# A change to a kernel

A Trainium2 kernel in raw Bass. Each change is traced through the code before it is run; then its result is given, and at the end why.

## The inputs

From the reference program:

~~~python
D_MODEL = 1024
BATCH = 1
SEQ = 256
DEPTH = 2
N_A_LAYERS = DEPTH // 2
N_B_LAYERS = DEPTH - N_A_LAYERS
PLE_DIM = 256
D_FF = 2816
EPS = 1e-6
N_SUBNORMS = 8
MLSTM_HEADS = 4
MLSTM_DV = D_MODEL // MLSTM_HEADS
MLSTM_DK = MLSTM_DV // 2
MLSTM_CHUNK = 128
MLSTM_QK_W = MLSTM_HEADS * MLSTM_DK
MLSTM_IN = 2 * MLSTM_QK_W + 2 * D_MODEL + 2 * MLSTM_HEADS
DIFF_HEAD_DIM = 64
DIFF_HEADS = D_MODEL // (2 * DIFF_HEAD_DIM)
Q_BLOCK = 128
DEPTH_2 = 1
D_CONV = D_MODEL
CONV_WIDTH = 3
N_HEADS = 16
HEAD_DIM = 64
D_ATTN = N_HEADS * HEAD_DIM
ATTN_PATTERNS = ((128, 1), (512, 4), (2048, 16))
QB = 128
IN_COLS = 4 * D_CONV + 4 * D_ATTN + 2 * D_MODEL
_drawn_inputs = setup_inputs
def setup_inputs(seed=0):
    out = dict(first_inputs(seed))
    for name, value in second_inputs(seed + 1).items():
        if name != "x":
            out[name + "_2"] = value
    return out
def setup_inputs(seed=0):
    import zlib
    import numpy as np
    out = dict(_drawn_inputs(seed))
    spreads = {}
    factors = {'norm_g_2': 8.0, 'b_merge_2': 42.401, 'final_g_2': 7.35, 'w_out_attn_2': 3.569}
    for name, (base, spread) in spreads.items():
        noise = np.random.default_rng([zlib.crc32(name.encode()), seed]).standard_normal(out[name].shape)
        drawn = base * np.exp(spread * noise) if base else spread * noise
        out[name] = jnp.asarray(drawn.astype(out[name].dtype))
    for name, factor in factors.items():
        out[name] = (out[name] * factor).astype(out[name].dtype)
    return out
~~~

## The kernel

This version passes the check below. Parts that the changes do not touch are left out, as marked.

~~~python
import math
from contextlib import ExitStack
import numpy as np
import concourse.bass as bass
from concourse import mybir
F32 = mybir.dt.float32
F32R = mybir.dt.float32r
BF16 = mybir.dt.bfloat16
I32 = mybir.dt.int32
ALU = mybir.AluOpType
ACT = mybir.ActivationFunctionType
AX = mybir.AxisListType.X
P = 128
TILES = 2
D = 1024
# ... lines 16 to 27 left out
PART = 512
# ... lines 29 to 32 left out
MH, MDK, MDV = 4, 128, 256
DH = 8
LAM0 = 0.8 - 0.6 * math.exp(-0.3)
AH, AD = 16, 64
LCOLS = 3 * P
FFN_SLOTS = 3 * NIT
_N = dict(F0=FFN_SLOTS, MI=12, MO=4, F1=FFN_SLOTS, P0=5, KV=8, F2=FFN_SLOTS, DQ=4, DO=4,
          F3=FFN_SLOTS, P1=5, HI=40, HC=4, HA=4, HO=4)
S = {}
_at = 0
for _k, _v in _N.items():
    S[_k] = _at
    _at += _v
TOTAL = _at
T = {k: i for i, k in enumerate(("F0", "MI", "MO", "F1", "P0", "KV", "F2", "DQ", "DO", "F3", "P1",
                                 "HI", "HC", "HA", "HO"))}
PRE = dict(F0=0, MI=1, F1=2, P0=3, KV=4, F2=4, DQ=5, F3=6, P1=7, HI=8)
# ... lines 50 to 52 left out
GAIN = dict(F0=0, MI=16, F1=32, P0=48, F2=64, DQ=80, F3=96, P1=112, KV=128, HI=136)
CONVW = 144
T_FACTOR = dict(MO=ZS, DO=ZS * (1.0 - LAM0))
H_ORDER = [8, 9, 10, 11, 12, 13, 0, 4, 1, 5, 6, 2, 7, 3, 14, 15, 16, 17, 18, 19]
H_UNIT_NO = {0: 0, 1: 2, 2: 4, 3: 6, 7: 8, 9: 10, 11: 12, 13: 14}
H_PLACE = {0: 0, 1: 1, 2: 0, 3: 1, 6: 0, 7: 0, 8: 1, 9: 1, 10: 0, 11: 0, 12: 1, 13: 1, 14: 0, 15: 1}
H_S_FREE = {2: 1, 3: 3, 6: 5, 8: 7, 10: 9, 12: 11, 14: 13, 15: 15}
H_CONVOLVE = {(9, 0): 0, (9, 1): 1, (10, 0): 2, (10, 1): 3, (11, 0): 4, (12, 0): 5, (12, 1): 6, (13, 0): 7}
# ... lines 61 to 66 stand in the diff
    if j == 2 * PRE["DQ"] and not t:
        return 2 * j - 1
    return 2 * j + t
# ... lines 70 to 84 left out
def program(nc, A, out):
    ctx = ExitStack()
    with ctx:
        def sb(name, shape, dt=F32):
            return ctx.enter_context(nc.sbuf_tensor(name, shape, dt))
        def sem(name):
            return ctx.enter_context(nc.semaphore(name))
        w_raw = sb("w_raw", [P, NRAW, SLOT])
        w_hi = sb("w_hi", [P, NSPL, SLOT], F32R)
# ... lines 94 to 103 stand in the diff
        squares = sb("squares", [P, D], BF16)
        ident = sb("ident", [P, P])
        causal = sb("causal", [P, LCOLS])
        upto = sb("upto", [P, P])
        ones = sb("ones", [P, P])
        last_row = sb("last_row", [P, P])
        gcol = sb("gcol", [P, 168])
        ssq = sb("ssq", [P, 40])
        meansq = sb("meansq", [P, 40])
        zed = sb("zed", [P, 40])
        nt_ = sb("nt_", [P, 16])
        rstd = sb("rstd", [P, 20])
        f_ssq = sb("f_ssq", [P, 4])
        f_stat = sb("f_stat", [P, 8])
        wg_raw = sb("wg_raw", [P, KT, 8])
        wg_hi = sb("wg_hi", [P, KT, 8], F32R)
        wg_lo = sb("wg_lo", [P, KT, 8], F32R)
        rel = sb("rel", [P, LCOLS])
        times = sb("times", [P, LCOLS])
        ARENA = 13856
        arena = sb("arena", [P, ARENA])
        def area(at, *shape):
            n = int(np.prod(shape))
            assert at + n <= ARENA, (at, shape)
            v = arena[:, at:at + n]
            if len(shape) == 2:
                v = v.rearrange("p (a b) -> p a b", a=shape[0])
            if len(shape) == 3:
                v = v.rearrange("p (a b c) -> p a b c", a=shape[0], b=shape[1])
            return v
# ... lines 134 to 172 left out
        h_v = area(0, TILES, D)
        h_kT = area(2048, 8, 256)
        h_qT = area(4096, 8, 256)
        h_o = area(4096, 8, TILES, P)
        h_s = area(6144, 2, TILES, 512)
# ... lines 178 to 187 stand in the diff
        h_m = area(6144, TILES, D)
        f_gain = area(8192, D)
# ... lines 190 to 194 left out
        iota_i = arena[:, 8448:8448 + LCOLS].bitcast(I32)
        iand_i = arena[:, 8832:8832 + 2 * LCOLS].bitcast(I32)
        build = area(9600, 4, LCOLS)
        bg_bc = sb("bg_bc", [P, 8])
        warm_rows = arena[:, 11776:12032].bitcast(BF16)
        acc = ctx.enter_context(nc.psum_tensor("acc", [P, TILES, D], F32))
        gu = ctx.enter_context(nc.psum_tensor("gu", [P, TILES, 512], F32))
        tb = ctx.enter_context(nc.psum_tensor("tb", [P, 2, 512], F32))
# ... lines 203 to 220 left out
        dve_link = sem("dve_link")
# ... lines 222 to 226 left out
        ht_lo_ready = sem("ht_lo_ready")
# ... lines 228 to 259 left out
        def tok(t):
            return slice(t * P, (t + 1) * P)
# ... lines 262 to 284 left out
        def h_rows(n):
            return (hT_hi, hT_lo) if n % 2 else (hE_hi, hE_lo)
# ... lines 287 to 339 left out
        h_pl_ready = sem("h_pl_ready")
        h_scores = sem("h_scores")
# ... lines 342 to 349 stand in the diff
        h_conv = sem("h_conv")
        h_z_ready = sem("h_z_ready")
# ... lines 352 to 359 left out
        def _(sp):
            def small_loads():
                sp.dma_start(rows2[0:8], A["kv_norm"].rearrange("(k c) -> k c", c=P)).then_inc(rows2_landed, 16)
                sp.dma_start(rows2[8:16], A["norm_g_2"][0].rearrange("(k c) -> k c", c=P)
                             ).then_inc(rows2_landed, 16)
                sp.dma_start(rows2[16:40], A["conv_w_2"][0].rearrange("w (k c) -> (w k) c", c=P)
                             ).then_inc(rows2_landed, 16)
                sp.dma_start(p_nat, A["p"][0, 0].rearrange("(t p) c -> p t c", p=P)).then_inc(p_landed, 16)
                sp.dma_start(bg_bc[:], A["mlstm_b_gates"].broadcast_to([P, 8])).then_inc(wg_landed, 16)
                sp.dma_start(wg_raw[:], A["mlstm_w_in"][0].rearrange("(k p) c -> p k c", p=P)[:, :, 3072:3080]
                             ).then_inc(wg_landed, 16)
            def load(slot, halves):
                if slot.turn is None and slot.s == 1:
                    sp.wait_ge(x_landed[0], 16)
                    sp.dma_start(x[:, 1, :], A["x"][0, tok(1), :]).then_inc(x_landed[1], 16)
                if slot.turn is None and slot.s == 2:
                    sp.wait_ge(raw_landed[0], 32)
                if slot.turn is None and slot.s == NRAW:
                    small_loads()
                if slot.turn is None and slot.s == NRAW + 1:
                    sp.dma_start(gain_bc, A["norm_g"][0, 1].rearrange("(o d) -> o d", o=1).broadcast_to([P, D])
                                 ).then_inc(gain_landed, 16)
                if slot.turn is not None or slot.s >= NRAW:
                    sp.wait_ge(lo_ready, slot.count(-NRAW))
                for view, src in halves:
                    sp.dma_start(view, src).then_inc(raw_landed[slot.raw], 16)
            def ffn(name, w_in, w_out):
# ... lines 387 to 401 left out
                with sp.Fori(0, (NIT - 3) // 2) as i:
# ... lines 403 to 407 left out
                a = At(s0 + FFN_SLOTS - 4)
                up(NIT - 1, a, 0)
# ... lines 410 to 416 stand in the diff
                    order = [(c, j) for j in range(2) for c in cols]
                for i, (col, j) in enumerate(order):
                    slot = At(s0 + i)
# ... lines 420 to 425 stand in the diff
                src = w_proj.rearrange("(f p) c -> p f c", p=P)
                load(slot, [(dst[:, f, :], src[:, f, :]) for f in range(2)])
                linear(S[name] + 1, w_gate, (0, 512))
            both = (0, 512)
            ffn("F0", A["w_ffn_in"][0, 0], A["w_ffn_out"][0, 0])
            linear(S["MI"], A["mlstm_w_in"][0], [512 * c for c in range(6)])
            linear(S["MO"], A["mlstm_w_out"][0], both)
            ffn("F1", A["w_ffn_in"][0, 1], A["w_ffn_out"][0, 1])
            ple("P0", A["w_ple_proj"][0], A["w_ple_gate"][0])
            linear(S["KV"], A["w_kv"], [512 * c for c in range(4)])
            ffn("F2", A["w_ffn_in"][1, 0], A["w_ffn_out"][1, 0])
            linear(S["DQ"], A["diff_w_q"][0], both)
# ... lines 438 to 444 stand in the diff
            for t in range(TILES):
                sp.wait_ge(out_ready, t + 1)
                sp.dma_start(out[0, tok(t), 0:512], f_out[:, t, 0:512]).then_inc(out_landed, 16)
                sp.wait_ge(out_half_ready, t + 1)
                sp.dma_start(out[0, tok(t), 512:1024], f_out[:, t, 512:1024]).then_inc(out_landed, 16)
            sp.wait_ge(out_landed, 32 * TILES)
        @block.gpsimd
        def _(pool):
            pool.iota(iota_i[:, 0:P], pattern=[[-1, P]], base=256, channel_multiplier=1).then_inc(iota_ready, 1)
            pool.iota(iota_i[:, P:LCOLS], pattern=[[-1, 2 * P]], base=256 + P,
                      channel_multiplier=1).then_inc(iota_ready, 1)
            pool.memset(ident[:], 0.0).then_inc(ident_ready, 1)
            pool.wait_ge(ident_ready, 1)
            pool.affine_select(out=ident[:], in_=ident[:], compare_op=ALU.not_equal, fill=1.0, base=0,
# ... lines 459 to 466 left out
            pool.affine_select(out=causal[:, P:LCOLS], in_=causal[:, P:LCOLS], compare_op=ALU.is_ge, fill=FAR,
# ... lines 468 to 472 left out
            def subtract(slot):
                pool.wait_ge(hi_ready, slot.count())
                for part in range(SLOT // PART):
                    cols = slice(PART * part, PART * part + PART)
                    ins = pool.tensor_tensor(w_lo[:, slot.spl, cols], w_raw[:, slot.raw, cols],
                                             w_hi[:, slot.spl, cols].bitcast(F32), ALU.subtract)
                ins.then_inc(lo_ready, 1)
            pool.wait_ge(lo_ready, 1)
            subtract(At(1))
            pool.wait_ge(lo_ready, 3)
            for s in range(3, NSPL):
                subtract(At(s))
            pool.wait_ge(wg_split, 1)
            pool.tensor_tensor(wg_lo[:], wg_raw[:], wg_hi[:].bitcast(F32), ALU.subtract).then_inc(wg_split, 1)
            with pool.Fori(0, TOTAL // NSPL - 1) as i:
                for j in range(NSPL):
                    subtract(At(NSPL + j, i))
            for s in range(TOTAL - TOTAL % NSPL, TOTAL):
                subtract(At(s))
        @block.scalar
        def _(act):
# ... lines 494 to 498 left out
            def round_hi(slot):
# ... lines 500 to 502 left out
                nc.scalar.copy(w_hi[:, slot.spl, :], w_raw[:, slot.raw, :]).then_inc(hi_ready, 1)
# ... lines 504 to 506 left out
            def load_gain(row):
                act.dma_start(gain_bc, row.rearrange("(o d) -> o d", o=1).broadcast_to([P, D])
# ... lines 509 to 521 left out
            def t_hi(q, t, halves=(0, 1)):
                for half in halves:
# ... lines 524 to 526 left out
                    if q in GAIN:
                        act.wait_ge(t_scaled, scaled_units(u))
                        nc.scalar.copy(hi, b).then_inc(t_hi_ready, 1)
# ... lines 530 to 535 left out
                    else:
                        nc.scalar.copy(hi, b).then_inc(t_hi_ready, 1)
            def boundary(following, post_sum, between=lambda: None, late=lambda: None):
# ... lines 539 to 549 left out
                if following in ("KV", "HI"):
# ... lines 551 to 562 left out
            def ffn(name, following):
# ... lines 564 to 567 left out
                def iteration(n, a, has_down):
# ... lines 569 to 585 left out
                    if n < NIT - 1:
                        silu(1)
                        if n == 0 and name == "F0":
                            ahead(a)
                            ahead(b)
                            act.wait_ge(wg_landed, 32)
                            nc.scalar.copy(wg_hi[:], wg_raw[:]).then_inc(wg_split, 1)
# ... lines 593 to 599 stand in the diff
                        return
                    def hidden_hi(t):
                        act.wait_ge(ht_in_psum, turned_count(f, n, t))
                        nc.scalar.copy((hT_hi, xT_hi)[t][:, 0:2, tok(t)],
# ... lines 604 to 612 left out
                def skewed_two():
                    def silu(n, t):
# ... lines 615 to 618 left out
                            act.wait_ge(rstd_ready, 2 * m + t + 1)
                        nc.scalar.activation(sg[:, n, :], gu[:, n, 0:CH], ACT.Silu,
# ... lines 621 to 627 stand in the diff
                    ahead(At(s0 + 1))
                    silu(1, 0)
# ... lines 630 to 643 left out
                def by_rows(n, i, a):
# ... lines 645 to 651 left out
                    for j in range(2):
                        act.wait_ge(h_ready, i * 4 + (2 * NIT * f + 2 * n + j + 1))
                        nc.scalar.copy(h_rows(n)[0][:, j, :], up_rows(j)[:, 0:2 * P]).then_inc(row_hi_ready, 1)
# ... lines 655 to 658 left out
            def p_hi(layer):
                act.wait_ge(pt_in_psum, layer + 1)
                nc.scalar.copy(pT_hi[:], (acc[:, 1, 0:512], tb[:, 1, :])[layer].rearrange("p (k c) -> p k c", k=2)
# ... lines 662 to 687 left out
            def mlstm():
# ... lines 689 to 722 left out
                nc.scalar.copy(m_C.rearrange("p (a b) -> p a b", a=2), gu[:]).then_inc(m_state_ready, 1)
# ... lines 724 to 727 left out
                def turned_p(t):
                    act.wait_ge(m_pt_in_psum, t + 1)
                    nc.scalar.copy(m_PT[t], tb[:, t, :]).then_inc(m_pt_ready, 1)
# ... lines 731 to 756 left out
            def diff():
                m, s0 = PRE["DQ"], S["DQ"]
                def evacuate(t, half):
                    act.wait_ge(rstd_ready, 2 * m + t + 1)
                    act.wait_ge((tile0_used, slot_used)[t], s0 + 2 * half + 2)
                    cols = slice(512 * half, 512 * half + 512)
# ... lines 763 to 781 left out
                def turned(i):
# ... lines 783 to 785 left out
                    nc.scalar.copy(difT[:, i % 2, :], tb[:, 1, 0:256]).then_inc(d_dt_ready, 1)
# ... lines 787 to 798 left out
                load_gain(A["norm_g"][1, 3])
# ... lines 800 to 846 left out
            def hybrid():
                m, s0 = PRE["HI"], S["HI"]
                def r(t):
                    return rstd[:, 2 * m + t:2 * m + t + 1]
                def step(k):
                    h = k
                    if h < AH:
                        act.wait_ge(h_negmax, h + 1)
                        at = 0
                        for t in range(TILES):
                            e = h_sc[:, h % 2, at:at + P * (t + 1)]
# ... lines 858 to 869 stand in the diff
                        w = H_UNIT_NO[c] + t
                        act.wait_ge(h_pl_in_psum, w + 1)
                        nc.scalar.copy(dst[:, :, tok(t)], tb[:, 1, :].rearrange("p (k c) -> p k c", k=4)
                                       ).then_inc(h_pl_ready, 1)
                steps = 0
                for c in range(20):
                    for j in range(2):
                        if 2 * c + j >= 2 and c < 18:
# ... lines 878 to 884 stand in the diff
                        act.wait_ge(rstd_ready, 2 * m + 2)
                        for t in range(TILES):
# ... lines 887 to 890 left out
                    if c == 15:
                        act.wait_ge(h_conv, 8)
                        act.dma_start(h_bm, A["b_merge_2"].broadcast_to([P, 2 * D])).then_inc(h_bm_landed, 16)
# ... lines 894 to 901 left out
                for t in range(TILES):
                    act.wait_ge((tile0_used, slot_used)[t], S["HC"])
                    act.wait_ge(h_z_ready, 4)
                    for half in range(2):
                        nc.scalar.copy(xT_hi[:, 4 * half:4 * half + 4, tok(t)],
# ... lines 907 to 912 left out
                act.dma_start(f_gain, A["final_g_2"].rearrange("(o d) -> o d", o=1).broadcast_to([P, D])
# ... lines 914 to 926 left out
                for t in range(TILES):
                    for half in range(2):
                        cols = slice(512 * half, 512 * half + 512)
                        act.wait_ge(x_ready, x_count(8, t, half))
                        nc.scalar.activation(squares[:, cols], x[:, t, cols], ACT.Square,
# ... lines 932 to 937 left out
            def first_hi(part):
                act.wait_ge(raw_landed[0], At(0).raw_count())
                cols = slice(512 * part, 512 * part + 512)
                nc.scalar.copy(w_hi[:, 0, cols], w_raw[:, 0, cols]
                               ).then_inc(first_hi_part if part < 3 else hi_ready, 1)
            act.dma_start(x[:, 0, :], A["x"][0, tok(0), :]).then_inc(x_landed[0], 16)
            act.dma_start(rows1, A["norm_g"].rearrange("l n (k c) -> (l n k) c", c=P)).then_inc(rows1_landed, 16)
# ... lines 945 to 971 left out
            act.dma_start(p_nat, A["p"][1, 0].rearrange("(t p) c -> p t c", p=P)).then_inc(p_landed, 16)
            act.dma_start(lamv, A["diff_lambda"][0].rearrange("(o a) d -> o (a d)", o=1).broadcast_to([P, 256])
                          ).then_inc(d_landed, 16)
            act.dma_start(subln, A["diff_subln"].rearrange("o d -> d o")).then_inc(d_landed, 16)
# ... lines 976 to 999 left out
        def _(dve):
# ... lines 1001 to 1006 left out
            def rsqrt_steps(sums, mean, z, tmp, inv_n, root=None):
                link(v.tensor_scalar(mean, sums, inv_n, EPS, ALU.mult, ALU.add))
                link(v.tensor_scalar(z.bitcast(I32), mean.bitcast(I32), -0.5, MAGIC, ALU.mult, ALU.add))
                for c in (3.0, 12.0, 768.0):
# ... lines 1011 to 1013 left out
                    else:
                        link(v.tensor_tensor(tmp, z, mean, ALU.mult))
                        link(v.tensor_tensor(tmp, tmp, z, ALU.mult))
                        to = z if root is None or c < 768.0 else root
# ... lines 1018 to 1025 left out
            def t_units(q, t, halves=(0, 1), amid=None):
# ... lines 1027 to 1031 left out
                def low(u):
                    half = u % 2
                    dve.wait_ge(t_hi_ready, u + 1)
                    to = (slice(4 * half, 4 * half + 4), tok(t))
# ... lines 1036 to 1041 left out
                    else:
                        v.tensor_tensor(xT_lo[:, to[0], to[1]], b, hi, ALU.subtract).then_inc(t_lo_ready, 1)
# ... lines 1044 to 1057 left out
            def boundary(name, gain_no, weight, last_slot, following, before=None, between=None):
                n = POST[name]
                dve.wait_ge(gain_landed, 16 * gain_no)
                for t in range(TILES):
# ... lines 1062 to 1067 left out
                    for half in range(2):
                        cols = slice(512 * half, 512 * half + 512)
# ... lines 1070 to 1073 left out
                        y = acc[:, t, cols]
                        link(v.scalar_tensor_tensor(y, y, zed[:, i:i + 1], gain_bc[:, cols], ALU.mult, ALU.mult))
                        v.scalar_tensor_tensor(x[:, t, cols], y, weight * ZS, x[:, t, cols],
# ... lines 1077 to 1082 left out
                    elif t and following in ("KV", "HI"):
# ... lines 1084 to 1092 left out
            def ffn(name, gain_no, following):
# ... lines 1094 to 1097 left out
                def by_rows(n, i):
# ... lines 1099 to 1117 left out
                    for j in range(2):
                        dve.wait_ge(row_hi_ready, i * 4 + row_count(f, n, 2, j))
                        ins = v.tensor_tensor(lo[:, j, :], up_rows(j)[:, 0:2 * P], hi[:, j, :].bitcast(F32), ALU.subtract)
                    ins.then_inc(ht_lo_ready, 1)
                def iteration(n):
# ... lines 1123 to 1139 left out
                        hidden(0)
                    if n < NIT - 1:
# ... lines 1142 to 1149 stand in the diff
                        v.tensor_tensor((hT_lo, xT_lo)[t][:, 0:2, tok(t)],
                                        tb[:, t, 0:2 * P].rearrange("p (k c) -> p k c", k=2),
                                        (hT_hi, xT_hi)[t][:, 0:2, tok(t)].bitcast(F32), ALU.subtract
                                        ).then_inc(ht_lo_ready, 1)
# ... lines 1154 to 1156 left out
                def skewed_two():
                    def hidden(n, t):
                        dve.wait_ge(silu_ready, 2 * NIT * f + 2 * t + n + 1)
                        v.scalar_tensor_tensor((hs, hs_next)[n][:, t, :], gu[:, n, CH:2 * CH],
                                               rstd[:, 2 * m + t:2 * m + t + 1], sg[:, n, :], ALU.mult, ALU.mult
# ... lines 1162 to 1169 stand in the diff
                    t_units(name, 1, amid=first_hidden)
                    hidden(1, 0)
# ... lines 1172 to 1189 left out
            def p_lo(layer):
                dve.wait_ge(pt_hi_ready, layer + 1)
                v.tensor_tensor(pT_lo[:], (acc[:, 1, 0:512], tb[:, 1, :])[layer].rearrange("p (k c) -> p k c", k=2),
                                pT_hi[:].bitcast(F32), ALU.subtract).then_inc(pt_lo_ready, 1)
# ... lines 1194 to 1199 left out
            def mlstm():
# ... lines 1201 to 1225 left out
                v.scalar_tensor_tensor(m_lf.rearrange("p (t h) -> p t h", t=2), f, 0.0,
                                       m_l.rearrange("p (t h) -> p t h", t=2), ALU.min, ALU.subtract
# ... lines 1228 to 1230 left out
                link(v.tensor_tensor(m_a.rearrange("p (t h) -> p t h", t=2), li,
                                     m_b.rearrange("p (t h) -> p t h", t=2), ALU.subtract))
                def diag(t):
                    v.tensor_tensor(m_diag.rearrange("p (h c) -> p h c", h=MH),
                                    ident[:].unsqueeze(1).broadcast_to([P, MH, P]),
                                    m_a[:, 4 * t:4 * t + 4].unsqueeze(2).broadcast_to([P, MH, P]),
# ... lines 1237 to 1258 left out
                v.tensor_tensor(m_exp0[:, 4:8], m_a[:, 0:4], m_lrow[:, 4:8], ALU.subtract).then_inc(m_exps, 1)
# ... lines 1260 to 1263 left out
                v.tensor_tensor(m_exp1[:, 4:8], m_prev, m_mx[:, 4:8], ALU.subtract).then_inc(m_exps, 1)
# ... lines 1265 to 1294 left out
                v.reciprocal(m_rden, m_den).then_inc(m_rden_ready, 1)
# ... lines 1296 to 1302 left out
                def gate_gain(c, t):
                    dve.wait_ge(m_o_gate, 2 * (c - 4) + t + 1)
                    cols = slice(512 * (c - 4), 512 * (c - 4) + 512)
# ... lines 1306 to 1311 left out
                for t in range(TILES):
# ... lines 1313 to 1320 left out
                    for h in range(MH):
                        cols = slice(MDV * h, MDV * h + MDV)
# ... lines 1323 to 1331 left out
            def diff():
# ... lines 1333 to 1371 left out
                def normed(t, half):
                    c = 32 + 8 * t + 4 * half
                    cols = slice(512 * half, 512 * half + 512)
                    v.tensor_tensor(qn[:, t, cols].rearrange("p (h c) -> p h c", h=4),
                                    acc[:, t, cols].rearrange("p (h c) -> p h c", h=4),
                                    hstat[:, c:c + 4].unsqueeze(2).broadcast_to([P, 4, P]), ALU.mult
                                    ).then_inc(d_y_ready, 1)
                def lam():
                    dve.wait_ge(d_lamexp, 1)
                    link(v.tensor_scalar(lamp[:, 5:6], lamp[:, 3:4], lamp[:, 2:3], -LAM0, ALU.subtract, ALU.add))
# ... lines 1382 to 1423 left out
            def hybrid():
                m, s0 = PRE["HI"], S["HI"]
# ... lines 1426 to 1430 left out
                def step(k):
                    h = k
# ... lines 1433 to 1439 stand in the diff
                        v.tensor_reduce(st[:, 2:3], s[:, 0:P], AX, ALU.min)
                        v.tensor_reduce(st[:, 3:4], s[:, P:LCOLS], AX, ALU.min).then_inc(h_negmax, 1)
                    h = k - 1
                    if 0 <= h < AH:
                        dve.wait_ge(h_exped, h + 1)
                        s = h_sc[:, h % 2, :]
                        v.tensor_tensor_reduce(s[:, 0:P], s[:, 0:P], times[:, 0:P], 1.0, 0.0, ALU.mult, ALU.add,
# ... lines 1447 to 1460 stand in the diff
                        dve.wait_ge((tile0_used, slot_used)[t], s0 + 2 * c + 2)
                        if c in H_S_FREE:
                            dve.wait_ge(h_pl_in_psum, H_S_FREE[c] + t)
                        s = h_s[:, H_PLACE[c], t, :] if c in H_PLACE else None
                        if c < 2:
                            ins = v.tensor_scalar(s, bank(c, t), r(t), float(AD) ** -0.5, ALU.mult, ALU.mult)
                        elif c < 4 or c in (6, 8):
                            ins = v.tensor_scalar(s, bank(c, t), r(t), None, ALU.mult)
                        elif c < 6:
                            ins = v.tensor_scalar(h_v[:, t, 512 * (c - 4):512 * (c - 4) + 512], bank(c, t), r(t),
# ... lines 1471 to 1499 left out
                steps = 0
                for c in range(18):
# ... lines 1502 to 1508 stand in the diff
                            convolve(H_CONVOLVE[c, j])
                    if c < 10 or c in (11, 13):
                        take(c)
                    elif c in (14, 15):
                        dve.wait_ge(h_o_ready, AH)
                        for t in range(TILES):
                            dve.wait_ge(h_silu, H_SILU[c] - 1 + t)
                            o = h_o[:, 4 * (c - 14):4 * (c - 14) + 4, t, :]
                            v.tensor_tensor(o, o, h_s[:, H_PLACE[c], t, :].rearrange("p (k c) -> p k c", k=4),
                                            ALU.mult).then_inc(h_gated, 1)
# ... lines 1519 to 1521 left out
                for t in range(TILES):
                    gate_before_sigmoid(18, t)
                    gate_before_sigmoid(19, t)
                    for half in range(2):
                        dve.wait_ge(t_hi_ready, 4 * T["HC"] + 2 * t + half + 1)
                        at = (slice(4 * half, 4 * half + 4), tok(t))
                        v.tensor_tensor(xT_lo[:, at[0], at[1]], h_zT[:, at[0], at[1]],
                                        xT_hi[:, at[0], at[1]].bitcast(F32), ALU.subtract).then_inc(t_lo_ready, 1)
                dve.wait_ge(h_sig, 4)
                for t in range(TILES):
                    dve.wait_ge((tile0_used, slot_used)[t], S["HC"] + 4)
                    for half, src in enumerate((gu, tb)):
                        cols = slice(512 * half, 512 * half + 512)
                        ins = v.tensor_tensor(h_m[:, t, cols], src[:, t, :], h_gc[:, t, cols], ALU.mult)
# ... lines 1536 to 1544 left out
                for t in range(TILES):
                    z, tmp, mean, part = (f_stat[:, 4 * t + i:4 * t + i + 1] for i in range(4))
                    for half, src in enumerate((gu, tb)):
                        cols = slice(512 * half, 512 * half + 512)
                        dve.wait_ge((tile0_used, slot_used)[t], S["HO"] + 2 * half + 2)
                        v.tensor_tensor(x[:, t, cols], src[:, t, :], x[:, t, cols], ALU.add
                                        ).then_inc(x_ready, 1)
                        dve.wait_ge(x_ready, x_count(8, t, half))
                        v.scalar_tensor_tensor(f_out[:, t, cols], x[:, t, cols], ZS, f_gain[:, cols],
# ... lines 1554 to 1560 left out
                    for c in (3.0, 12.0, 768.0):
                        link(v.tensor_scalar(tmp, z, mean, z, ALU.mult, ALU.mult))
                        ins = v.tensor_scalar(z, tmp, c, z, ALU.subtract, ALU.mult)
# ... lines 1564 to 1569 left out
            def build_tables():
                dve.wait_ge(iota_ready, 2)
                fdist, m4, m16 = (build[:, i, :] for i in range(3))
                v.tensor_scalar(iand_i[:, 0:LCOLS], iota_i, 3, None, ALU.bitwise_and)
                v.tensor_scalar(iand_i[:, LCOLS:2 * LCOLS], iota_i, 15, None, ALU.bitwise_and)
                link(v.tensor_scalar(fdist, iota_i, -256.0, None, ALU.add))
                v.tensor_scalar(m4, iand_i[:, 0:LCOLS], 0.0, None, ALU.is_equal)
                link(v.tensor_scalar(m16, iand_i[:, LCOLS:2 * LCOLS], 0.0, None, ALU.is_equal))
# ... lines 1578 to 1581 left out
                link(v.tensor_tensor(rel[:], m4, fdist, ALU.subtract))
# ... lines 1583 to 1587 left out
            def first_lo():
                for part in range(4):
                    cols = slice(512 * part, 512 * part + 512)
# ... lines 1591 to 1641 left out
        def _(pe):
            mm = nc.tensor.matmul
# ... lines 1644 to 1739 left out
            def ffn(name, following):
                f, s0 = FFN_NO[name], S[name]
                def gate_up_rows(n, i, a):
                    for half in range(2):
                        slot = a.plus(half)
                        pe.wait_ge(lo_ready, slot.count())
                        for part, pair_of in enumerate((gate_rows, up_rows)):
                            if half == 0 and part == 0:
                                pe.wait_ge(h_ready, i * 4 + (2 * NIT * f + 2 * n))
                            if half == 0 and part == 1:
                                pe.wait_ge(ht_lo_ready, i * 2 + ht_count(f, n - 1))
# ... lines 1751 to 1767 left out
                def down_n(n, turn, slot):
                    pe.wait_ge(ht_lo_ready, ht_count(f, n) if turn is None else turn * 2 + ht_count(f, n))
# ... lines 1770 to 1845 left out
                pe.wait_ge(ht_lo_ready, ht_count(f, n - 1))
# ... lines 1847 to 1849 left out
                pe.wait_ge(ht_lo_ready, ht_count(f, n, 0))
# ... lines 1851 to 1854 left out
                down_tile(a.plus(3), xT_hi, xT_lo, 1, False, True, amid=lambda: t_of_x(following, 0, (0,)),
                          low=lambda: pe.wait_ge(ht_lo_ready, ht_count(f, n, 1)))
# ... lines 1857 to 1881 left out
            def mlstm():
# ... lines 1883 to 1904 left out
                def cumulate():
                    pe.wait_ge(m_logf, 1)
                    mm(tb[:, 1, 16:24], upto[:], m_lf, start=True, stop=True).then_inc(m_cum, 1)
                chunk(2, {0: turn_gates, 3: cumulate})
                def spread(t):
# ... lines 1910 to 1912 left out
                    mm(tb[:, 0, :], ones[:], m_diag, start=True, stop=True).then_inc(m_spread, 1)
                chunk(3, {0: lambda: spread(0)})
                pe.wait_ge(m_last_rhs, 1)
                mm(tb[:, 1, 24:32], last_row[:], m_last, start=True, stop=True).then_inc(m_last_in_psum, 1)
# ... lines 1917 to 2129 left out
            def hybrid():
                s0 = S["HI"]
                def step(k):
                    h = k
                    if h < AH and h % 2 == 0:
                        if h == 0:
# ... lines 2136 to 2170 stand in the diff
                    w = H_UNIT_NO[c] + t
                    if 0 < w <= 12:
# ... lines 2173 to 2175 left out
                    for k in range(4):
                        ins = nc.tensor.transpose(tb[:, 1, tok(k)], h_s[:, H_PLACE[c], t, tok(k)], ident[:])
                    ins.then_inc(h_pl_in_psum, 1)
                by_tile(s0, 4, "HI", acc_outs, (lambda: t_of_x("HI", 1, (0,)), None), lambda: t_of_x("HI", 1, (1,)))
                steps = 0
                for c in range(2, 18):
# ... lines 2182 to 2185 left out
                    for j in range(2):
                        for t in range(TILES):
# ... lines 2188 to 2194 stand in the diff
                    for i in range(4):
                        if i == 0:
# ... lines 2197 to 2209 left out
                pe.wait_ge(h_o_ready, AH)
# ... lines 2211 to 2214 left out
            def turn_gains(part):
                if part == 1:
                    pe.wait_ge(rows1_landed, 16)
                    nc.tensor.transpose(acc[:, 0, 0:P], rows1, ident[:]).then_inc(gcol_in_psum, 1)
                else:
                    pe.wait_ge(rows2_landed, 16 * 3)
                    nc.tensor.transpose(acc[:, 0, 512:552], rows2[0:40], ident[0:40, 0:40]
                                        ).then_inc(gcol_in_psum, 1)
            def keep_warm(count):
                for _ in range(count):
                    mm(gu[:, 1, :], warm_rows[:, 0:P], warm_rows, start=True, stop=True)
# ... lines 2226 to 2236 left out
            def turn_keys(t):
                pe.wait_ge(kv_copied, 4)
                for w in (2 * t, 2 * t + 1):
                    if t:
                        pe.wait_ge(kt_ready, w - 1)
                    for k in range(4):
                        ins = nc.tensor.transpose(acc[:, w % 2, tok(k)], kn[:, t, tok(4 * (w % 2) + k)], ident[:])
# ... lines 2244 to 2282 left out
~~~

## The check

Each version is built for the chip and then run in the instruction-level simulator with its race detector on. The run must end, and the outputs must be finite and agree with the reference within bounds. A version can fail by a data race, a semaphore race, a deadlock, NaN or inf, wrong values, a read of memory that it has not written, or a refusal by the build. The simulator fills memory that was never written with NaN and refuses most reads of bytes that still belong to an earlier tile.

## Change 1, to the kernel above

~~~diff
--- before.py
+++ after.py
@@ -61,6 +61,8 @@
 H_UNITS_AT = {(2, 0): 0, (2, 1): 1, (3, 0): 2, (4, 0): 3, (8, 1): 7, (10, 1): 9, (12, 1): 11, (14, 1): 13}
 H_EVAC = {**{c: 2 * c + 2 for c in range(10)}, 11: 22, 13: 24}
 H_SILU = {10: 2, 12: 4, 14: 6, 15: 8}
+H_TURN_SLOT = 19
+H_STEPS = 16 + 5
 def sum_no(j, t):
     if j == 2 * POST["F2"] + 1 and t:
         return 2 * j + 2
@@ -94,10 +96,8 @@
         w_lo = sb("w_lo", [P, NSPL, SLOT], F32R)
         xT = sb("xT", [P, KT, 2, TILES * P], F32R)
         xT_hi, xT_lo = xT[:, :, 0, :], xT[:, :, 1, :]
-        hT_hi = sb("hT_hi", [P, 2, TILES * P], F32R)
-        hT_lo = sb("hT_lo", [P, 2, TILES * P], F32R)
-        hE_hi = sb("hE_hi", [P, 2, TILES * P], F32R)
-        hE_lo = sb("hE_lo", [P, 2, TILES * P], F32R)
+        hidden_T = sb("hidden_T", [P, 4, 2, TILES * P], F32R)
+        hT_hi, hT_lo, hE_hi, hE_lo = (hidden_T[:, i] for i in range(4))
         pT_hi = sb("pT_hi", [P, 2, TILES * P], F32R)
         pT_lo = sb("pT_lo", [P, 2, TILES * P], F32R)
         x = sb("x_res", [P, TILES, D])
@@ -178,10 +178,14 @@
         h_uT = area(8192, 8, 256)
         h_zT = area(10240, 8, 256)
         h_sc = area(12288, 2, LCOLS)
-        h_pT = area(13056, 2, LCOLS)
+        h_pb = area(13056, 4, 2 * 3 * 32)
+        h_pT = hidden_T[:].rearrange("p f k c -> p (f k c)").bitcast(F32)[:, 0:4 * LCOLS].rearrange(
+            "p (w i n) -> p w i n", w=2, i=6)
+        h_bounce = [nc.dram_tensor(f"h_bounce{w}", (4, P, 2 * LCOLS // 4), F32, kind="Internal").ap()
+                    for w in range(2)]
         h_mx = area(13824, 2, 4)
         h_den = area(13832, 4, 2)
-        h_rden = area(13840, 4, 2)
+        h_rden = area(13840, 8, 2)
         h_gc = area(0, TILES, D)
         h_ga = area(2048, TILES, D)
         h_bm = area(8192, 2 * D)
@@ -342,8 +346,9 @@
         h_negmax = sem("h_negmax")
         h_exped = sem("h_exped")
         h_p_ready = sem("h_p_ready")
-        h_pt_in_psum = sem("h_pt_in_psum")
-        h_pt_ready = sem("h_pt_ready")
+        h_blocks_turned = sem("h_blocks_turned")
+        h_bounced = sem("h_bounced")
+        h_pt_landed = sem("h_pt_landed")
         h_pv_in_psum = sem("h_pv_in_psum")
         h_o_ready = sem("h_o_ready")
         h_silu = sem("h_silu")
@@ -410,7 +415,20 @@
                 up(NIT - 1, a.plus(1), 1)
                 down(NIT - 2, a.plus(2))
                 down(NIT - 1, a.plus(3))
-            def linear(s0, w, cols, halves_first=False):
+            def turn_heads(m):
+                sp.wait_ge(h_blocks_turned, 2 * m + 2)
+                if m:
+                    sp.wait_ge(h_pt_landed, 64 * m)
+                for i in range(4):
+                    sp.dma_start(h_bounce[m % 2][i].rearrange("(j b) n -> b j n", j=4), h_pb[32 * i:32 * i + 32]
+                                 ).then_inc(h_bounced, 16)
+                if m >= 2:
+                    sp.wait_ge(h_pv_in_psum, 2 * m - 2)
+                sp.wait_ge(h_bounced, 64 * (m + 1))
+                for i in range(4):
+                    sp.dma_start(h_pT[:, m % 2, :, 32 * i:32 * i + 32],
+                                 h_bounce[m % 2][i].rearrange("c (n a) -> c n a", a=32)).then_inc(h_pt_landed, 16)
+            def linear(s0, w, cols, halves_first=False, after={}):
                 src = w.rearrange("(k p) c -> p k c", p=P)
                 order = [(c, j) for c in cols for j in range(2)]
                 if halves_first:
@@ -420,6 +438,8 @@
                     dst = w_raw[:, slot.raw, :].rearrange("p (k c) -> p k c", k=4)
                     load(slot, [(dst[:, 2 * k:2 * k + 2, :],
                                  src[:, 4 * j + 2 * k:4 * j + 2 * k + 2, col:col + 512]) for k in range(2)])
+                    if i in after:
+                        turn_heads(after[i])
             def ple(name, w_proj, w_gate):
                 slot = At(S[name])
                 dst = w_raw[:, slot.raw, :].rearrange("p (f c) -> p f c", f=2)
@@ -438,7 +458,8 @@
             linear(S["DO"], A["diff_w_out"][0], both, halves_first=True)
             ffn("F3", A["w_ffn_in"][1, 1], A["w_ffn_out"][1, 1])
             ple("P1", A["w_ple_proj"][1], A["w_ple_gate"][1])
-            linear(S["HI"], A["w_in_2"][0], [512 * c for c in H_ORDER])
+            linear(S["HI"], A["w_in_2"][0], [512 * c for c in H_ORDER],
+                   after={H_TURN_SLOT + 2 * m: m for m in range(AH // 2)})
             linear(S["HC"], A["w_out_conv_2"][0], both)
             linear(S["HA"], A["w_out_attn_2"][0], both)
             linear(S["HO"], A["w_o_2"][0], both)
@@ -593,7 +614,7 @@
                         if has_down and name != "F0":
                             ahead(a.plus(2))
                         act.wait_ge(ht_in_psum, turned_count(f, n))
-                        nc.scalar.copy(hT_hi[:], tb[:, 0, :].rearrange("p (k c) -> p k c", k=2)
+                        nc.scalar.copy(hT_hi, tb[:, 0, :].rearrange("p (k c) -> p k c", k=2)
                                        ).then_inc(ht_hi_ready, 1)
                         if has_down and name == "F0":
                             ahead(a.plus(2))
@@ -621,7 +642,7 @@
                                              scale=rstd[:, 2 * m + t:2 * m + t + 1]).then_inc(silu_ready, 1)
                     def turned(n):
                         act.wait_ge(ht_in_psum, turned_count(f, n))
-                        nc.scalar.copy(hT_hi[:], tb[:, 0, :].rearrange("p (k c) -> p k c", k=2)
+                        nc.scalar.copy(hT_hi, tb[:, 0, :].rearrange("p (k c) -> p k c", k=2)
                                        ).then_inc(ht_hi_ready, 1)
                     silu(0, 0)
                     t_hi(name, 1)
@@ -858,12 +879,6 @@
                             ins = nc.scalar.activation(e, e, ACT.Exp, scale=-1.0, bias=h_mx[:, h % 2, 2 + t:3 + t])
                             at += P * (t + 1)
                         ins.then_inc(h_exped, 1)
-                    h = k - 2
-                    if 0 <= h < AH:
-                        act.wait_ge(h_pt_in_psum, h + 1)
-                        if h >= 2:
-                            act.wait_ge(h_pv_in_psum, h - 1)
-                        nc.scalar.copy(h_pT[:, h % 2, :], tb[:, 0, 0:LCOLS]).then_inc(h_pt_ready, 1)
                 def units(c):
                     dst = H_UNITS[c]
                     for t in range(TILES):
@@ -878,7 +893,7 @@
                             ahead(At(s0 + 2 * c + j))
                         if H_UNITS.get(H_UNITS_AT.get((c, j))) is not None:
                             units(H_UNITS_AT[c, j])
-                        if c >= 5 and steps < AH + 3:
+                        if c >= 5 and steps < H_STEPS:
                             step(steps)
                             steps += 1
                     if c in (10, 12, 14, 15):
@@ -1142,8 +1157,8 @@
                         if n:
                             take_row()
                         dve.wait_ge(ht_hi_ready, turned_count(f, n))
-                        v.tensor_tensor(hT_lo[:], tb[:, 0, :].rearrange("p (k c) -> p k c", k=2),
-                                        hT_hi[:].bitcast(F32), ALU.subtract).then_inc(ht_lo_ready, 1)
+                        v.tensor_tensor(hT_lo, tb[:, 0, :].rearrange("p (k c) -> p k c", k=2),
+                                        hT_hi.bitcast(F32), ALU.subtract).then_inc(ht_lo_ready, 1)
                         return
                     def hidden_lo(t):
                         dve.wait_ge(ht_hi_ready, turned_count(f, n, t))
@@ -1162,8 +1177,8 @@
                                                ).then_inc(h_ready, 1)
                     def low(n):
                         dve.wait_ge(ht_hi_ready, turned_count(f, n))
-                        v.tensor_tensor(hT_lo[:], tb[:, 0, :].rearrange("p (k c) -> p k c", k=2),
-                                        hT_hi[:].bitcast(F32), ALU.subtract).then_inc(ht_lo_ready, 1)
+                        v.tensor_tensor(hT_lo, tb[:, 0, :].rearrange("p (k c) -> p k c", k=2),
+                                        hT_hi.bitcast(F32), ALU.subtract).then_inc(ht_lo_ready, 1)
                     def first_hidden():
                         dve.wait_ge(rstd_ready, 2 * m + 1)
                         hidden(0, 0)
@@ -1433,7 +1448,7 @@
                     if h < AH:
                         dve.wait_ge(h_scores, h + 1)
                         if h >= 2:
-                            dve.wait_ge(h_pt_in_psum, h - 1)
+                            dve.wait_ge(h_blocks_turned, h - 1)
                         s, st = h_sc[:, h % 2, :], h_mx[:, h % 2, :]
                         link(v.scalar_tensor_tensor(s, rel[:], -(2.0 ** (-8.0 * (h + 1) / AH)),
                                                     gu[:, h % 2, 0:LCOLS], ALU.mult, ALU.subtract))
@@ -1447,14 +1462,18 @@
                                                h_den[:, h % 4, 0:1])
                         link(v.tensor_tensor_reduce(s[:, P:LCOLS], s[:, P:LCOLS], times[:, P:LCOLS], 1.0, 0.0,
                                                     ALU.mult, ALU.add, h_den[:, h % 4, 1:2]))
-                        v.reciprocal(h_rden[:, h % 4, :], h_den[:, h % 4, :]).then_inc(h_p_ready, 1)
-                    h = k - 3
+                        v.reciprocal(h_rden[:, h % 8, :], h_den[:, h % 4, :]).then_inc(h_p_ready, 1)
+                        if h >= 2 and h % 2 == 0:
+                            dve.wait_ge(h_bounced, 64 * (h // 2))
+                        to = h_pb[:, :, 96 * (h % 2):96 * (h % 2) + 96].rearrange("p j (n a) -> p n j a", n=3)
+                        v.transpose(to, s.rearrange("p (n j b) -> p n j b", n=3, j=4)).then_inc(h_blocks_turned, 1)
+                    h = k - 5
                     if 0 <= h < AH:
                         dve.wait_ge(h_pv_in_psum, h + 1)
                         at = AD * (h % 2)
                         v.tensor_tensor(h_o[:, h // 2, :, at:at + AD],
                                         gu[:, h % 2, LCOLS:512].rearrange("p (t c) -> p t c", t=2),
-                                        h_rden[:, h % 4, :].unsqueeze(2).broadcast_to([P, TILES, AD]), ALU.mult
+                                        h_rden[:, h % 8, :].unsqueeze(2).broadcast_to([P, TILES, AD]), ALU.mult
                                         ).then_inc(h_o_ready, 1)
                 def take(c):
                     for t in range(TILES):
@@ -1502,7 +1521,7 @@
                     for j in range(2):
                         if H_UNITS_AT.get((c, j)) in (11, 13):
                             z_units(c - 1)
-                        if c >= 5 and steps < AH + 3:
+                        if c >= 5 and steps < H_STEPS:
                             step(steps)
                             steps += 1
                         if (c, j) in H_CONVOLVE:
@@ -2136,35 +2155,26 @@
                             pe.wait_ge(h_pl_ready, 8)
                         if h >= 2:
                             pe.wait_ge(h_negmax, h)
-                        if h >= 4:
-                            pe.wait_ge(h_o_ready, h - 3)
+                        if h >= 6:
+                            pe.wait_ge(h_o_ready, h - 5)
                         for t in range(TILES):
                             for a in range(2):
                                 b = slice(AD * a, AD * a + AD)
                                 ins = mm(gu[:, a, P * t:P * t + P * (t + 1)], h_qT[b, h // 2, tok(t)],
                                          h_kT[b, h // 2, 0:P * (t + 1)], start=True, stop=True)
                         ins.then_inc(h_scores, 2)
-                    h = k - 2
+                    h = k - 5
                     if 0 <= h < AH:
-                        pe.wait_ge(h_p_ready, h + 1)
-                        if h >= 1:
-                            pe.wait_ge(h_pt_ready, h)
-                        for i in range(3):
-                            ins = nc.tensor.transpose(tb[:, 0, tok(i)], h_sc[:, h % 2, tok(i)], ident[:])
-                        ins.then_inc(h_pt_in_psum, 1)
-                    h = k - 3
-                    if 0 <= h < AH:
-                        pe.wait_ge(h_pt_ready, h + 1)
-                        if h + 2 < AH:
-                            pe.wait_ge(h_negmax, h + 3)
-                        if h >= AH - 2:
+                        pe.wait_ge(h_pt_landed, 64 * (h // 2 + 1))
+                        if h >= 2:
                             pe.wait_ge(h_o_ready, h - 1)
                         o = gu[:, h % 2, LCOLS:512]
-                        pt = h_pT[:, h % 2, :]
                         vc = slice(AD * h, AD * h + AD)
-                        mm(o[:, 0:AD], pt[:, 0:P], h_v[:, 0, vc], start=True, stop=True)
-                        mm(o[:, AD:2 * AD], pt[:, P:2 * P], h_v[:, 0, vc], start=True, stop=False)
-                        mm(o[:, AD:2 * AD], pt[:, 2 * P:3 * P], h_v[:, 1, vc], start=False, stop=True
+                        def keys(n):
+                            return h_pT[:, (h // 2) % 2, 3 * (h % 2) + n, :]
+                        mm(o[:, 0:AD], keys(0), h_v[:, 0, vc], start=True, stop=True)
+                        mm(o[:, AD:2 * AD], keys(1), h_v[:, 0, vc], start=True, stop=False)
+                        mm(o[:, AD:2 * AD], keys(2), h_v[:, 1, vc], start=False, stop=True
                            ).then_inc(h_pv_in_psum, 1)
                 def unit(c, t):
                     pe.wait_ge(h_evac, H_EVAC[c])
@@ -2188,7 +2198,7 @@
                             across_tile(At(s0 + 2 * c + j), j, t, acc_outs(c % 2, t))
                             if (c, j) in H_UNITS_AT:
                                 unit(H_UNITS_AT[c, j], t)
-                        if c >= 5 and steps < AH + 3:
+                        if c >= 5 and steps < H_STEPS:
                             step(steps)
                             steps += 1
                 for t in range(TILES):
~~~

### Trace

1. Hunks in order.
   - Constants: `H_TURN_SLOT = 19`, `H_STEPS = 16 + 5`.
   - Four hidden tiles become views of `hidden_T` [P,4,2,256].
   - `h_pb` takes arena 13056..13823. `h_pT` moves onto `hidden_T`. Two DRAM tensors `h_bounce` appear. `h_rden` grows to 8 entries.
   - `h_pt_in_psum` and `h_pt_ready` give way to `h_blocks_turned`, `h_bounced`, `h_pt_landed`.
   - SP gains `turn_heads(m)`, run after HI loads 19, 21, ..., 33.
   - `hT_hi[:]` and `hT_lo[:]` lose `[:]`.
   - ScalarE loses its `tb` copy.
   - VectorE gains `v.transpose`; its evacuation moves from `k - 3` to `k - 5`.
   - TensorE loses the transposes; PV moves to `k - 5` with new waits.
   - Three step loops (four sites with the steps count) run `H_STEPS` steps instead of `AH + 3`.

2. Sizes. `hidden_T` holds 4*2*256 = 2048 words, and `h_pT` takes 4*384 = 1536 as [2,6,128]. `h_pb` is 768 words, ending at 13824 where `h_mx` begins. `h_rden` is 16 words from 13840, ending at 13856 = `ARENA`. SBUF growth is nil. These fit.

3. Does the data arrive transposed? With i the query quadrant, the 32x32 block transpose gives `h_pb[32i+b, j, 96*(h%2)+32n+a] = s[32i+a, 128n+32j+b]`; the vector page of the Trainium skill confirms that VectorE transposes only 32x32 blocks, SBUF to SBUF. The store, with "(j b) n -> b j n", puts this at `h_bounce[i][32j+b][...]`. The load puts row c = 32j+b into partition c, columns 32i+a of index 3*(h%2)+n. `keys(n)` therefore has keys on partitions and queries on columns, as `lhsT` needs. Both DMAs take partitions through dim 0 on the SBUF side. Values agree.

4. DMA reuse. For m = 0 SP waits for `h_blocks_turned` 2, stores four times (`h_bounced` 64), waits 64, then loads four times (`h_pt_landed` 64). For m = 3 it waits for 8 blocks and `h_pt_landed` 192, then `h_pv_in_psum` 4 (heads 0..3, of which 2 and 3 read `h_pT[:,1]`), then `h_bounced` 256. VectorE at even h waits for `64 * (h // 2)` before rewriting `h_pb`. Each wait asks for the full total and no later pair's increments can be in flight before that total has landed, since SP waits for it first, so a partial count from a later DMA cannot satisfy it. The `hidden_T` bytes were last used by the FFNs; the HI scores that precede every block come later in TensorE's order.

5. Can SP's stall starve the weights? `turn_heads(m)` needs block 2m+1, made at VectorE step 2m+2, at c = 6+m. Before that stands, for m = 0 to 4 and 6, `take(5+m)`, which needs slots through 11+2m. SP has already loaded through 19+2m. The wait for `h_pv_in_psum` 2m-2 needs TensorE step 2m+2, after slot 12+2m, also loaded. TensorE's PV of head 2m stands after slot 15+2m and needs load 19+2m. That load waits for `lo_ready` of slot 19+2m-NRAW; NRAW is in left-out lines. No cycle shows for the early pairs.

6. PSUM. PV of head h writes bank `gu[:, h % 2]`, columns 384..511, while VectorE reads scores from columns 0..383 of the same bank. The removed `pe.wait_ge(h_negmax, h + 3)` kept them apart. For odd h, the next same-bank scores are head h+6, read at VectorE step h+6, after step h+5 has waited for that PV: ordered. For even h, head h+4 is read at VectorE step h+4. PV at TensorE step h+5 waits only for `h_pt_landed` (VectorE step h+2) and `h_o_ready` h-1 (step h+3). At h = 0 nothing printed orders the read of head 4's scores before PV 0. The PSUM page warns that a different address of one bank still collides. In time, the read normally begins as soon as the scores land, a whole weight slot before the PV, so an actual overlap is possible rather than certain. This stays an open hazard.

7. The other readers of `h_o_ready`. Scores at step k wait for `h - 5`, at even h >= 6: at k = 6 one head, evacuated at VectorE step 5, whose PV was TensorE step 5. At k = 14 it needs 9 heads, the last evacuated at step 13. PV at h = 15 needs 14, the last of them at step 18. All are produced earlier.

8. Does every consumer of the finished heads stand after the longer pipeline? VectorE's loop is `for c in range(18): for j in range(2)`, with `if c >= 5 and steps < H_STEPS: step(steps)`. Steps go one per (c, j): c = 5 runs 0 and 1; c = 10 runs 10 and 11; c = 13 runs 16 and 17; c = 14 runs 18 and 19; c = 15, j = 0 runs 20. After the j loop of c = 14 comes:
   `elif c in (14, 15): dve.wait_ge(h_o_ready, AH)`.
   AH is 16. The printed increment of `h_o_ready` is in VectorE's own step, at `h = k - 5`. Step 19 evacuates head 14, so the count by then can be at most 15. Head 15 is evacuated in step 20, which VectorE issues only at c = 15, after this wait.
   Before the change, the offset was 3 and the steps were 0..18: step 18 evacuated head 15 at c = 14, j = 0, ahead of the same wait. The two added steps moved it past.

9. Does anything else raise `h_o_ready`? The one printed `.then_inc(h_o_ready, 1)` is the evacuation; TensorE only waits on it, for example `pe.wait_ge(h_o_ready, AH)` after its loop. The lines from the `for j` loop through the gating are printed without a gap, so no extra step is hidden. VectorE's queue therefore waits for an instruction behind it on the same queue. TensorE can finish PV 15, yet the result is never taken and the output DMAs never issue.

10. Other additions. `h_rden[:, h % 8, :]` is written at step h+1, read at h+5 and reused at h+9, all on VectorE. `h_den` with `% 4` is consumed in the same step. The transpose reads `s` after the linked second reduction. Nothing printed here shows a refusal: both operands of the transpose are 4-byte and in SBUF.

11. Weighing. The self-wait at c = 14 is met on every schedule: `h_o_ready` stops at 15 and the wait wants 16. The unguarded same-bank PV of step 6 comes earlier in the run but depends on whether the detector counts disjoint columns in one bank that are not overlapping in time. The certain fault ranks first; the forecast is a hang.

Verdict before the run: it deadlocks (chance of passing: 3 in 100).

### Result

The version failed with a data race.

~~~text
PsumBankConflict: PSUM bank conflict (core 0): PE WRITE(gu) and the earlier DVE READ(gu) both use PSUM bank 4, partitions 0-31, and nothing orders them: the earlier instruction is DVE instruction #1343 and engine PE is only synchronized with DVE instructions through #1334.
Prior Instruction I-4653 : DVE TensorScalarPtr wait:S[h_blocks_turned]>=3 out=[dt.float32@arena_set+12288:[[13856, 128], [1, 384]]] in=[dt.float32@rel_set:[[384, 128], [1, 384]], -0.1767766952966369, dt.float32@gu_set:[[1024, 128], [1, 384]]] op0=AluOpType.mult reverse0=False op1=AluOpType.subtract reverse1=False apply_transpose=False is_tensor_scalar_addr=False is_scalar_tensor_tensor=True is_tensor_tensor_scan=False negate_second_output=False  update:S[dve_link]++1
Current Instruction I-9318 :  PE Matmult wait:S[h_pt_landed]>=64 out=[dt.float32@gu_set+384:[[1024, 128], [1, 64]]] in=[dt.float32@arena_set:[[13856, 128], [1, 64]], dt.float32@hidden_T_set:[[2048, 128], [1, 128]]] start_tensor_calc=True stop_tensor_calc=True tile_size=(128, 128) tile_position=(0, 0) 
~~~

## Trying a fix

Step 6's hazard: DVE #1343, scale -0.17678, is head 4's score read; the PE write to gu+384 behind h_pt_landed>=64 is PV 0, synchronized only through #1334. PV needs h_negmax through head h+4, PV 11 included. Step 8's self-wait needs the remaining steps run first.

~~~diff
--- before.py
+++ after.py
@@ -1530,4 +1530,7 @@
                         take(c)
                     elif c in (14, 15):
+                        while steps < H_STEPS:
+                            step(steps)
+                            steps += 1
                         dve.wait_ge(h_o_ready, AH)
                         for t in range(TILES):
@@ -2166,4 +2169,5 @@
                     h = k - 5
                     if 0 <= h < AH:
+                        pe.wait_ge(h_negmax, min(h + 5, AH))
                         pe.wait_ge(h_pt_landed, 64 * (h // 2 + 1))
                         if h >= 2:
~~~

At TensorE step k the PV now waits for min(k, 16) score reads, all made by VectorE step k - 1, so no cycle arises and PV 11 is covered too. VectorE runs step 20 before the h_o_ready wait; it needs TensorE at c = 15, whose accumulator bank take(13) has likely freed. The left-out waits at c = 15 and the late weight loads behind turn_heads(7) are the remaining risk, together with a later fault that the race hid. Chance of passing: 77 in 100.

The patched version passed the check.

The pass shows no race between the PVs and the score reads, and no hang at c = 14; neither hunk was tested alone, and the patched version was not run on a chip. Both cure: one supplies the missing order, the other issues step 20 before the wait for 16. Gating c = 14 now follows step 20. "has likely freed" guesses at left-out lines.

## Why change 1 failed

The rule comes from the PSUM page of the Trainium skill: two engines that access one bank and quadrant at the same time collide even at disjoint columns. Before the change, `pe.wait_ge(h_negmax, h + 3)` protected these lines at the old offset, where head h + 2's scores were the last that VectorE read in PV's bank before it waited for that PV. The checker asks for an order; on a chip an actual overlap raises an error and spoils data.

The trace in hindsight. Step 11 went wrong. Step 6 had found exactly this pair, yet step 11 ranked it below the hang because it "depends on whether the detector counts disjoint columns in one bank". The PSUM page settled the columns beforehand: a different address of the bank still collides. As for time, the checker asks for an order, so probable spacing does not close the matter. The order is missing on every schedule, and PV 0 is at TensorE step 5, long before c = 14.

Steps 8 and 9 recount correctly. The failing run stopped before that self-wait, and the patched version mends it, so no run showed the hang itself.

Step 6 is also too broad where it calls odd h ordered. At h = 11 there is no head 17, and TensorE step 16 writes no scores and so asks for no `h_negmax`. PV 11 waits for `h_o_ready` 10 (VectorE step 14), while head 15's scores in the same bank are read at VectorE step 15, and nothing printed orders the two. The patched version asks for 16 there.

Step 1 speaks of "four sites" of step loops; the diff changes three.

To carry over. When a pipeline offset moves a PSUM access, check that waits order it, before or after, against each access of another engine to the same bank and quadrant, whatever the columns, and rank a missing order as a fault even if the two would seldom overlap.
